# A change to a kernel

A Trainium2 kernel in raw Bass. Each change is traced through the code before it is run; then its result is given, and at the end why.

## The inputs

From the reference program:

~~~python
D_MODEL = 1024
BATCH = 1
SEQ = 512
DEPTH = 1
DEC_BATCH = 1
DEC_SEQ = 64
PAST_LEN = 256
CHUNK = 64
QBLOCK = 128
HEAD_DIM = 64
A_HEADS = 8
A_KV_HEADS = 2
IDX_HEADS = 8
IDX_DIM = 64
B_HEADS = 4
TOPK_MAX = 256
D_FF = -(-8 * D_MODEL // (3 * 256)) * 256
ROPE_THETA = 10000.0
EPS = 1e-6
A_WIDTH = A_HEADS * HEAD_DIM
A_KV_WIDTH = A_KV_HEADS * HEAD_DIM
IDX_Q_WIDTH = IDX_HEADS * IDX_DIM
B_QK_WIDTH = B_HEADS * 2 * HEAD_DIM
B_V_WIDTH = B_HEADS * 2 * HEAD_DIM
IN_SPLITS = (A_WIDTH, A_KV_WIDTH, A_KV_WIDTH, IDX_Q_WIDTH, IDX_DIM, IDX_HEADS,
             B_QK_WIDTH, B_QK_WIDTH, B_V_WIDTH, D_MODEL, D_MODEL)
IN_COLS = sum(IN_SPLITS)
SPLIT_POINTS = tuple(sum(IN_SPLITS[:i + 1]) for i in range(len(IN_SPLITS) - 1))
IDX_SCALE = (IDX_HEADS * IDX_DIM) ** -0.5
ATTN_SCALE = HEAD_DIM ** -0.5
kernel_name = 'hybrid_dsa_diff_stream_encoder_step'
_drawn_inputs = setup_inputs
def setup_inputs(seed: int = 0) -> dict:
    key = jax.random.key(seed)
    ks = jax.random.split(key, 32)
    D = D_MODEL
    def nrm(k, shape, scale):
        return jax.random.normal(k, shape, jnp.float32) * scale
    return {
        'x_prompt': nrm(ks[0], (BATCH, SEQ, D), 1.0),
        'x_sample': nrm(ks[1], (DEC_BATCH, DEC_SEQ, D), 1.0),
        'cache_a_k': nrm(ks[2], (DEPTH, DEC_BATCH, PAST_LEN, A_KV_HEADS, HEAD_DIM), 1.0),
        'cache_a_v': nrm(ks[3], (DEPTH, DEC_BATCH, PAST_LEN, A_KV_HEADS, HEAD_DIM), 1.0),
        'cache_idx_k': nrm(ks[4], (DEPTH, DEC_BATCH, PAST_LEN, IDX_DIM), 1.0),
        'cache_b_k': nrm(ks[5], (DEPTH, DEC_BATCH, PAST_LEN, B_HEADS, 2, HEAD_DIM), 1.0),
        'cache_b_v': nrm(ks[6], (DEPTH, DEC_BATCH, PAST_LEN, B_HEADS, 2 * HEAD_DIM), 1.0),
        'c_prompt': nrm(ks[7], (BATCH, D), 1.0),
        'c_sample': nrm(ks[8], (DEC_BATCH, D), 1.0),
        'w_ada': nrm(ks[9], (DEPTH, D, 6 * D), 0.5 * D ** -0.5),
        'b_ada': nrm(ks[10], (DEPTH, 6 * D), 0.02),
        'g_pre_mix': 1.0 + nrm(ks[11], (DEPTH, D), 0.05),
        'g_post_mix': 1.0 + nrm(ks[12], (DEPTH, D), 0.05),
        'g_pre_ffn': 1.0 + nrm(ks[13], (DEPTH, D), 0.05),
        'g_post_ffn': 1.0 + nrm(ks[14], (DEPTH, D), 0.05),
        'w_in': nrm(ks[15], (DEPTH, D, IN_COLS), D ** -0.5),
        'lam_q1': nrm(ks[16], (DEPTH, HEAD_DIM), 0.1),
        'lam_k1': nrm(ks[17], (DEPTH, HEAD_DIM), 0.1),
        'lam_q2': nrm(ks[18], (DEPTH, HEAD_DIM), 0.1),
        'lam_k2': nrm(ks[19], (DEPTH, HEAD_DIM), 0.1),
        'w_o_a': nrm(ks[20], (DEPTH, A_WIDTH, D), A_WIDTH ** -0.5),
        'w_o_b': nrm(ks[21], (DEPTH, B_V_WIDTH, D), B_V_WIDTH ** -0.5),
        'w_out': nrm(ks[22], (DEPTH, D, D), D ** -0.5),
        'w_gate': nrm(ks[23], (DEPTH, D, D_FF), D ** -0.5),
        'w_up': nrm(ks[24], (DEPTH, D, D_FF), D ** -0.5),
        'w_down': nrm(ks[25], (DEPTH, D_FF, D), D_FF ** -0.5),
    }
def setup_inputs(seed=0):
    import zlib
    import numpy as np
    out = dict(_drawn_inputs(seed))
    spreads = {}
    factors = {'g_post_mix': 3.707, 'g_pre_ffn': 2.902, 'g_post_ffn': 3.882}
    for name, (base, spread) in spreads.items():
        noise = np.random.default_rng([zlib.crc32(name.encode()), seed]).standard_normal(out[name].shape)
        drawn = base * np.exp(spread * noise) if base else spread * noise
        out[name] = __import__('jax').numpy.asarray(drawn.astype(out[name].dtype))
    for name, factor in factors.items():
        out[name] = (out[name] * factor).astype(out[name].dtype)
    return out
~~~

## The kernel

This version passes the check below. Parts that the changes do not touch are left out, as marked.

~~~python
import math
from contextlib import ExitStack
import numpy as np
import concourse.bass as bass
from concourse import mybir
F32 = mybir.dt.float32
F32R = mybir.dt.float32r
ALU = mybir.AluOpType
ACT = mybir.ActivationFunctionType
AX = mybir.AxisListType
P = 128
D = 1024
KC = D // P
NS, NP_ = 64, 512
T = NS + NP_
# ... lines 16 to 43 left out
MBOFF = [sum(NKEY[:i]) for i in range(5)]
NG = 8
# ... lines 46 to 55 stand in the diff
RES_ORDER = (0, 1, 3, 2, 4, 6, 5, 7)
def plan():
    ch = [("ada", n, q) for n in range(4) for q in range(4)]
# ... lines 59 to 70 stand in the diff
C_GU = C_OUT + KC
C_DN = C_GU + 2 * FC
AT = {c: i for i, c in enumerate(CH)}
IN_RING = [i for i, c in enumerate(CH) if c[0] != "v"]
# ... lines 75 to 78 left out
KT_AT = {c: i for i, c in enumerate(KTILES)}
N_KI = ROPE_AT[("qi", 3)] + 1
def ring(c):
    return RING_AT[c] if c < C_OUT else c - KC
# ... lines 83 to 85 left out
def slot(c):
    return ring(c) % RING
def raw_slot(c):
    return (c - N_ADA0) % RAW
def split_after(c):
    r = ring(c)
    last = [IN_RING[i] if i < len(IN_RING) else i + KC for i in (r + RING - 1, r + RING)]
    return range(last[0] + 1, last[1] + 1)
def schedule():
# ... lines 95 to 107 left out
        topk(5)
    c = AT[("kb", 0)]
# ... lines 110 to 117 stand in the diff
        for i, u in enumerate(periods):
            for k in range(KC * i // n, KC * (i + 1) // n):
# ... lines 120 to 137 stand in the diff
        if u < NU:
            s += [("qk", u)]
        if 0 < u <= NU:
# ... lines 141 to 149 left out
        for part, half in ((fill[u][:cut], 0), (fill[u][cut:], 1)):
# ... lines 151 to 166 left out
def build(nc, a, o):
    with ExitStack() as ctx:
# ... lines 169 to 182 left out
        cstat, _ = sb("cstat", [P, KC * 4 + P - 4], F32R)
        cs4 = cstat[:, 0:KC * 4].rearrange("p (k f) -> p k f", f=4)
        row, _ = sb("row", [P, 512])
        ident, _ = sb("ident", [P, P])
        ones, _ = sb("ones", [P, P])
        ada, _ = sb("ada", [P, 48, 2])
# ... lines 189 to 207 left out
        t4, _ = sb("t4", [P, 4, 4])
# ... lines 209 to 229 left out
        oT, _ = sb("oT", [P, KC, T], F32, A0)
# ... lines 231 to 258 left out
        acc0, n = sb("acc0", [P, T], F32, n)
# ... lines 260 to 266 left out
        oth, n = sb("oth", [P, KC, T], F32R, n)
        assert n <= off_q0
        gate0, n = sb("gate0", [P, 2, T], F32, off_q0)
        otl, n = sb("otl", [P, KC, T], F32R, n)
        mt, n = sb("mt", [P, T], F32, n)
        gate1, n = sb("gate1", [P, 2, T], F32, n)
        gates = (gate0, gate1)
# ... lines 274 to 294 left out
        pj = [pb("pj0", [P, 2, 512]), pb("pj1", [P, 2, 512])]
        lg = pb("lg", [P, 2, 512])
        tb = pb("tb", [P, 512])
        pvb = pb("pvb", [P, 512])
        def sem(name):
            return ctx.enter_context(nc.semaphore(name))
# ... lines 301 to 310 left out
        w_hi = sem("w_hi")
        w_lo = sem("w_lo")
        w_lo_dve = sem("w_lo_dve")
        wv_lo = sem("wv_lo")
        ada_used = sem("ada_used")
        down_used = sem("down_used")
        pj_full = sem("pj_full")
        pj_act = sem("pj_act")
# ... lines 319 to 325 stand in the diff
        dve = sem("dve")
        ix_full, ix_relu, ix_acc = sem("ix_full"), sem("ix_relu"), sem("ix_acc")
        lam_dots, lam_exp = sem("lam_dots"), sem("lam_exp")
        qk_ready, mx_ready, e_ready, p_ready = sem("qk_ready"), sem("mx_ready"), sem("e_ready"), sem("p_ready")
        tr_ready, pt_ready, pt_used, o_ready = (sem("tr_ready"), sem("pt_ready"), sem("pt_used"),
                                                sem("o_ready"))
        on_rms, on_ready = sem("on_rms"), sem("on_ready")
        ot_hi, ot_lo = sem("ot_hi"), sem("ot_lo")
        m_ready, m_hi, m_lo = sem("m_ready"), sem("m_hi"), sem("m_lo")
        ysq_ready, acc_ready, acc_zero = sem("ysq_ready"), sem("acc_ready"), sem("acc_zero")
        y_ready, y_scaled, yr_ready = sem("y_ready"), sem("y_scaled"), sem("yr_ready")
        x1_dve, x1_pool, gg_ready = sem("x1_dve"), sem("x1_pool"), sem("gg_ready")
        f_hi, f_lo = sem("f_hi"), sem("f_lo")
        SCHED = schedule()
        takers = []
        tile_of = {}
        def tile(who, *names):
            for name in names:
# ... lines 344 to 350 stand in the diff
            if s[0] == "end":
# ... lines 352 to 359 stand in the diff
            if d + 1 < KC:
                tile("A", AT[("ga", d + 1)])
                if d == 0:
                    tile("D", ("otr", 3))
                tile("A", AT[("gb", d + 1)])
            tile("D", ("oa", d))
            tile("D", ("ob", d))
        T_OUT = len(takers)
        takers += ["A"] * KC
        tile_of["stat1"] = len(takers); takers.append("A")
        tile_of["stat2"] = len(takers); takers.append("A")
        T_GU = len(takers)
        takers += ["A", "D"] * FC
# ... lines 373 to 378 stand in the diff
            if n >= 2:
                who = takers[n - 2]
                pe.wait_ge(pj_act if who == "A" else pj_dve, taken(n - 2, who))
        SPANS = ((1, 0, NS), (0, NS, T))
        def two(ap):
# ... lines 384 to 394 stand in the diff
                eng.wait_ge(w_lo, lo_count(c))
        def wait_raw(eng, c):
            if c < N_ADA0:
                eng.wait_ge(raw0_in[c % RAW0], 16 * (c // RAW0 + 1))
            else:
                eng.wait_ge(raw_in[raw_slot(c)], 16 * ((c - N_ADA0) // RAW + 1))
        def raw_of(c):
            return raw0[:, c % RAW0, :] if c < N_ADA0 else raw[:, raw_slot(c), :]
        def wait_used(eng, c, turns=None, chunks=0):
# ... lines 404 to 413 left out
            elif CH[c][0] == "ada":
                eng.wait_ge(ada_used, sum(x[0] == "ada" for x in CH[:c + 1]))
                return
            elif CH[c][0] == "wo":
# ... lines 418 to 424 stand in the diff
        def wait_x1(eng, n, kc):
            if kc in RES_POOL:
                eng.wait_ge(x1_pool, n * len(RES_POOL) + RES_POOL.index(kc) + 1)
            else:
                eng.wait_ge(x1_dve, n * len(RES_DVE) + RES_DVE.index(kc) + 1)
# ... lines 430 to 437 left out
            return t[:, 0, :], t[:, 1, :]
        def rope_dst_free(eng, c):
# ... lines 440 to 446 stand in the diff
                if j >= 2:
                    eng.wait_ge(qk_ready, 5 * (j - 1))
            elif name == "ka":
                eng.wait_ge(qk_ready, 15)
            elif name == "qa":
                eng.wait_ge(qk_ready, 5 * (3 + j))
# ... lines 453 to 532 left out
        def _(act):
# ... lines 534 to 541 left out
            def hi_after(c):
                for x in split_after(c):
                    hi(x)
# ... lines 545 to 548 left out
            act.activation(cs4[:, :, 0:2], cf[:, :, :], ACT.Copy).then_inc(c_hi, 1)
            for c in range(RING):
# ... lines 551 to 562 stand in the diff
            for c in range(N_ADA0 - 2):
                if c == X_AFTER - RING + 1:
                    act.wait_ge(x_in, 32)
                    for kc in range(KC):
                        act.activation(sq0[:, kc, :], xt[:, kc, :], ACT.Square).then_inc(sq_ready, 1)
# ... lines 568 to 574 stand in the diff
            for kc in range(KC):
                act.wait_ge(hf_ready, kc + 1)
                act.activation(hh[:, kc, :], hf0[:, kc % 3, :], ACT.Copy).then_inc(h_hi, 1)
# ... lines 578 to 580 left out
                hi(c)
            act.wait_ge(lam_dots, 1)
# ... lines 583 to 589 stand in the diff
                    act.wait_ge(rope_o, r)
                act.activation(two(z[:, :]), pj_view(n), ACT.Copy).then_inc(pj_act, 1)
            def rope_split(c):
                name = CH[c]
# ... lines 594 to 596 left out
                if name in KT_AT:
# ... lines 598 to 601 left out
                    for m in range(2):
                        ins = act.activation(dst[:, 0, m, :], ro[:, r % 2, :], ACT.Copy, scale=hmask[:, m:m + 1])
                    ins.then_inc(rope_hi, 1)
                else:
# ... lines 606 to 612 stand in the diff
                   .then_inc(pj_act, 1)
            ix = 0
            sets = 0
            for s in SCHED:
                if s[0] == "end":
                    c = s[1]
                    if CH[c] in ROPE_AT:
                        rope_evac(c)
                    else:
                        gate(*CH[c])
# ... lines 623 to 635 stand in the diff
                    act.wait_ge(pj_act, taken(tile_of[("v", t)], "A"))
                    if t == 0:
# ... lines 638 to 671 left out
            for kc in (0, 1, 2, 4, 5, 6, 7, 3):
                if kc == 3:
                    gate("ga", 1)
                    hi_after(AT[("ga", 1)])
# ... lines 676 to 691 stand in the diff
            for d in range(KC):
                if d < KC - 1:
                    y_tile(T_OUT + d, d, sq1)
                    hi_after(C_OUT + d)
                else:
                    y_tile(T_OUT + d, d, sq1)
            rms(tile_of["stat1"], rms1, 1)
# ... lines 699 to 704 left out
            for kc in range(KC):
                act.wait_ge(hf_ready, KC + kc + 1)
                act.activation(hh2[:, kc, :], hf1[:, kc, :], ACT.Copy).then_inc(h_hi, 1)
            def hi_down(d, k):
                act.wait_ge(down_in[k], 16 * (d + 1))
                wait_used(act, C_DN + 2 * d + k - 2)
                act.activation(dhi[k][:, :], rawd[:, k, :], ACT.Copy).then_inc(w_hi, 1)
# ... lines 712 to 718 stand in the diff
                    if t == FC - 1:
                        hi_down(0, 0)
                    for k in range(2):
                        c = C_GU + 2 * t + k + RING
                        if c < C_DN:
                            act.wait_ge(raw_in[raw_slot(c)], i * 32 + 16 * ((c - N_ADA0) // RAW + 1))
                            wait_used(act, c - RING, i, 6)
                            act.activation(whi[:, slot(c), :], raw[:, raw_slot(c), :], ACT.Copy).then_inc(w_hi, 1)
# ... lines 727 to 742 left out
        def _(pool):
            pool.memset(cstat[:, :].bitcast(F32), 0.0).then_inc(consts, 1)
            pool.memset(ones[:, :], 1.0).then_inc(consts, 1)
            pool.memset(eps[:, :], EPS).then_inc(consts, 1)
            def lo(c):
                wait_raw(pool, c)
                pool.wait_ge(w_hi, c + 1)
                slot_free(pool, c)
                dst, h, src = wlo[:, slot(c), :], whi[:, slot(c), :], raw_of(c)
# ... lines 752 to 758 stand in the diff
            for kc in range(2, KC):
                pool.wait_ge(sq_ready, kc + 1)
                pool.wait_ge(acc_ready, kc - 1)
                pool.tensor_tensor(acc0[:, :], acc0[:, :], sq0[:, kc, :], ALU.add).then_inc(acc_ready, 1)
            pool.wait_ge(rstd_ready, 1)
            for kc in range(KC):
                pool.tensor_tensor(xt[:, kc, :], xt[:, kc, :], rstd0[:, :], ALU.mult).then_inc(xr_pool, 1)
# ... lines 766 to 777 left out
            for c in (N_ADA0 - 2, N_ADA0 - 1):
                lo_after(c)
            pool.wait_ge(trig_in, 32)
# ... lines 781 to 786 stand in the diff
                        if r >= 1:
                            pool.wait_ge(rope_o, r)
                        pool.tensor_tensor(zc[:, :], z[:, :], cos[:, :], ALU.mult).then_inc(zc_ready, 1)
                        pool.wait_ge(zs_ready, 2 * (r + 1))
                        pool.wait_ge(zc_ready, r + 1)
                        if r >= 2:
                            pool.wait_ge(rope_hi, r - 1)
                            pool.wait_ge(rope_lo, r - 1)
# ... lines 795 to 810 stand in the diff
            pool.wait_ge(ada_done, 12)
# ... lines 812 to 850 left out
            def gu_lo(i, t0, n_tiles):
                for t in range(t0, t0 + n_tiles):
                    for k in range(2):
                        c = C_GU + 2 * t + k + RING
                        if c < C_DN:
                            pool.wait_ge(raw_in[raw_slot(c)], i * 32 + 16 * ((c - N_ADA0) // RAW + 1))
                            pool.wait_ge(w_hi, i * 6 + (c + 1))
                            wait_used(pool, c - RING, i, 6)
                            pool.tensor_tensor(wlo[:, slot(c), :], raw[:, raw_slot(c), :],
                                               whi[:, slot(c), :].bitcast(F32), ALU.subtract).then_inc(w_lo, 1)
            gu_lo(0, 0, 1)
# ... lines 862 to 868 stand in the diff
                pool.wait_ge(down_in[k], 16 * (d + 1))
                pool.wait_ge(w_hi, C_DN + 2 * d + k + 1)
                wait_used(pool, C_DN + 2 * d + k - 2)
                pool.tensor_tensor(dlo[k][:, :], rawd[:, k, :], dhi[k][:, :].bitcast(F32), ALU.subtract)\
# ... lines 873 to 883 left out
        def _(v):
            chain = [0]
            def link(ins):
                chain[0] += 1
                ins.then_inc(dve, 1)
                v.wait_ge(dve, chain[0])
            v.wait_ge(consts, 3)
# ... lines 891 to 900 stand in the diff
            def lo(c):
                wait_raw(v, c)
                v.wait_ge(w_hi, c + 1)
                v.tensor_tensor(wlo[:, slot(c), :], raw_of(c), whi[:, slot(c), :].bitcast(F32), ALU.subtract)\
                 .then_inc(w_lo_dve, 1)
# ... lines 906 to 908 left out
            link(v.tensor_tensor(lamv[:, 0:2, :], lamv[:, 0:2, :], lamv[:, 2:4, :], ALU.mult))
            v.tensor_reduce(lam[:, 0:2], lamv[:, 0:2, :], AX.X, ALU.add).then_inc(lam_dots, 1)
            for c in range(N_ADA0 - 1):
                if c + RING < N_ADA0:
# ... lines 913 to 919 stand in the diff
            v.wait_ge(ada_done, 4)
            def gain_scale(n, sc):
                for w in range(2):
                    v.scalar_tensor_tensor(out=gs[:, n, :, w], in0=ada[:, sc:sc + KC, w], scalar=1.0,
                                           in1=gains[:, 2 * n, :], op0=ALU.add, op1=ALU.mult).then_inc(mod_ready, 1)
# ... lines 925 to 936 left out
            def v_lo_after(c):
                for x in split_after(c):
                    if x < C_OUT and CH[x][0] == "v":
# ... lines 940 to 945 stand in the diff
            t1 = mb[:, MBOFF[1]:MBOFF[1] + NKEY[1]]
            link(v.memset(t1, 0.0))
            link(v.memset(mb[0:64, MBOFF[1] + 64:MBOFF[1] + P], NEG))
            v.wait_ge(trig_in, 32)
            def rope(c):
                r = ROPE_AT[CH[c]]
                v.wait_ge(pj_act, taken(tile_of[c], "A"))
# ... lines 953 to 956 left out
            def rope_lo_part(c):
# ... lines 958 to 960 left out
                if name in KT_AT:
                    dst = kz_of(name)
                    for m in range(2):
                        ins = v.scalar_tensor_tensor(out=dst[:, 1, m, :], in0=ro[:, r % 2, :], scalar=hmask[:, m:m + 1],
                                                     in1=dst[:, 0, m, :].bitcast(F32), op0=ALU.mult, op1=ALU.subtract)
                    ins.then_inc(rope_lo, 1)
                else:
                    qh, ql = q_of(name)
# ... lines 969 to 975 stand in the diff
            for s in SCHED:
                if s[0] == "end":
# ... lines 978 to 987 stand in the diff
                    t = s[1]
                    v.wait_ge(pj_act, taken(tile_of[("v", t)], "A"))
                    link(v.tensor_scalar(wis[:, t, :], vt[:, 2 if t == 0 else 2 + t, VW:VWI], IDX_SCALE, None, ALU.mult))
# ... lines 991 to 1032 left out
                elif s[0] == "comb":
# ... lines 1034 to 1039 left out
                    if diff:
                        link(v.scalar_tensor_tensor(out=nlr[:, u:u + 1], in0=esum[:, u, 0:1], scalar=lam[:, 2:3],
                                                    in1=rsum[:, u, 1:2], op0=ALU.mult, op1=ALU.mult))
                        ins = v.scalar_tensor_tensor(out=e0, in0=e1_, scalar=nlr[:, u:u + 1], in1=e0, op0=ALU.mult,
# ... lines 1044 to 1051 left out
                elif s[0] == "pv":
# ... lines 1053 to 1055 left out
                    if diff:
                        if u == 0:
                            v.wait_ge(ix_full, 32)
                        link(v.tensor_scalar(ob[:, u, :], pvb[:, 0:P], rsum[:, u, 0:1], None, ALU.mult))
                        v.tensor_tensor_reduce(out=on[:, :], in0=ob[:, u, :], in1=ob[:, u, :], scale=1.0, scalar=0.0,
                                               op0=ALU.mult, op1=ALU.add, accum_out=osq[:, u:u + 1]).then_inc(o_ready, 1)
# ... lines 1062 to 1068 stand in the diff
                        ins.then_inc(o_ready, 1)
                elif s[0] == "bscale":
                    v.wait_ge(on_rms, 1)
                    link(v.reciprocal(orms[:, :], orms[:, :]))
                    link(v.tensor_scalar(orms[:, :], orms[:, :], 1.0 - LAM_INIT, None, ALU.mult))
                    for h in range(4):
                        for t in range(5):
# ... lines 1076 to 1105 stand in the diff
                    if i < len(RES_DVE):
                        kc = RES_DVE[i]
                        v.tensor_tensor(ymix[:, kc, :], ymix[:, kc, :], rstd[:, :], ALU.mult).then_inc(dve, 1)
                        chain[0] += 1
                    if i:
                        kc = RES_DVE[i - 1]
                        v.wait_ge(dve, chain[0] - (1 if i < len(RES_DVE) else 0))
                        v.tensor_tensor(x1[:, kc, :], ymix[:, kc, :], x[:, kc, :], ALU.add).then_inc(x1_dve, 1)
            v.wait_ge(pj_act, taken(tile_of["stat1"], "A"))
# ... lines 1115 to 1122 left out
            for kc in range(-2, KC):
                if (own := next(turn, None)) is not None:
                    v.tensor_tensor(xr1[:, own, :], x1[:, own, :], rstd2[:, :], ALU.mult).then_inc(xr_dve, 1)
                if kc >= 0:
                    modulated_lo(1, hf1[:, kc, :], hh2, hl2, kc)
# ... lines 1128 to 1134 stand in the diff
                    v.tensor_tensor(two(ft[:, :]), pj_view(n + 1), two(sg[:, :]), ALU.mult).then_inc(pj_dve, 1)
                    v.wait_ge(pj_dve, i * 3 + taken(n + 1, "D"))
                    v.wait_ge(f_hi, i * 3 + (t + 1))
                    at_ = bass.ds(i * 3 + t, 1)
                    v.tensor_tensor(fl[:, at_, :].rearrange("p a n -> p (a n)"), ft[:, :],
                                    fh[:, at_, :].rearrange("p a n -> p (a n)").bitcast(F32), ALU.subtract).then_inc(f_lo, 1)
# ... lines 1141 to 1143 left out
            v.wait_ge(pj_act, taken(tile_of["stat3"], "A"))
# ... lines 1145 to 1148 left out
        def _(pe):
            mm = pe.matmul
            pe.wait_ge(consts, 2)
# ... lines 1152 to 1173 stand in the diff
                    pe.wait_ge(*waits[i])
                    for h in range(2):
                        ins = mm(pj[tile % 2][:, h, 0:HALF], ones[:, :], x[:, h * HALF:(h + 1) * HALF], start=(i == 0),
                                 stop=(i == len(blocks_) - 1))
                ins.then_inc(pj_full, 1)
            def blocks(c, tile, kcs, xh, xl, first, last):
                for kc in kcs:
                    b = kc * P
                    for w, x in ((whi, xh), (whi, xl), (wlo, xh)):
                        for h in range(2):
                            ins = mm(pj[tile % 2][:, h, 0:HALF], w[:, slot(c), b:b + P], x[:, kc, h * HALF:(h + 1) * HALF],
                                     start=(kc == first and w is whi and x is xh),
                                     stop=(kc == last and w is wlo))
                return ins
            for c in range(N_ADA0):
# ... lines 1189 to 1198 stand in the diff
                if dst >= 4:
                    pe.wait_ge(on_ready, src + 1)
# ... lines 1201 to 1205 left out
                ins.then_inc(pj_full, 1)
# ... lines 1207 to 1209 left out
            for s in SCHED:
                if s[0] == "part":
# ... lines 1212 to 1215 left out
                    for kc in range(k0, k1):
                        if c == N_ADA0:
                            pe.wait_ge(h_lo, kc + 1)
# ... lines 1219 to 1228 stand in the diff
                    wait_lo(pe, AT[("v", KC - 1)])
                elif s[0] == "v":
# ... lines 1231 to 1277 left out
                elif s[0] == "pv":
# ... lines 1279 to 1284 left out
                    for m in range(1 if diff else 2):
# ... lines 1286 to 1289 left out
                        for b in range(NBLK[t]):
                            ins = mm(pvb[:, at_:at_ + P], pt[:, n % 3, b * P:(b + 1) * P],
# ... lines 1292 to 1305 stand in the diff
                    tile = tile_of[(name, d)]
                    pj_free(pe, tile)
# ... lines 1308 to 1313 stand in the diff
                pj_free(pe, tile)
                for kc in range(KC):
                    if d == 0:
                        pe.wait_ge(m_lo, kc + 1)
                    ins = blocks(C_OUT + d, tile, [kc], mh, ml, 0, KC - 1)
                ins.then_inc(pj_full, 1)
            stat(tile_of["stat1"], [acc1, sq1[:, KC - 1, :]], [(acc_ready, 2 * (KC - 1)), (ysq_ready, KC)])
# ... lines 1321 to 1327 left out
                        pe.wait_ge(pj_act if who == "A" else pj_dve, i * 3 + taken(tile - 2, who))
# ... lines 1329 to 1383 left out
def kernel(**inputs):
# ... lines 1385 to 1445 left out
    kb = _np.stack([k[KT_AT[("kb", h)]] for h in range(4)], axis=1)
    res = [y[NS:].reshape(1, NP_, D), y[:NS].reshape(1, NS, D)]
    for rows, v in ((slice(NS, T), vp), (slice(0, NS), vs)):
# ... lines 1449 to 1453 left out
~~~

## The check

Each version is built for the chip and then run in the instruction-level simulator with its race detector on. The run must end, and the outputs must be finite and agree with the reference within bounds. A version can fail by a data race, a semaphore race, a deadlock, NaN or inf, wrong values, a read of memory that it has not written, or a refusal by the build. The simulator fills memory that was never written with NaN and refuses most reads of bytes that still belong to an earlier tile.

## Change 1, to the kernel above

~~~diff
--- before.py
+++ after.py
@@ -46,10 +46,10 @@
 NU = NG * 5
 RING, RAW, RAW0 = 3, 3, 7
 X_AFTER = 4
-C_STAT0 = 8
+C_STAT0 = 7
 N_ADA0 = 16
 def group_chunks(g):
-    return {0: [("kb", 1), ("qb", 1)], 1: [("kb", 2), ("qb", 2)], 2: [("kb", 3), ("qb", 3)],
+    return {0: [("qb", 1)], 1: [("kb", 2), ("qb", 2)], 2: [("kb", 3), ("qb", 3)],
             3: [("ka", 0), ("qa", 0)], 4: [("qa", 1)], 5: [("qa", 2)], 6: [("qa", 3)], 7: [("ga", 0)]}[g]
 RES_POOL = (2, 5)
 RES_DVE = (0, 1, 3, 4, 6, 7)
@@ -59,12 +59,14 @@
     ch += [("ki", 0)]
     for j in range(4):
         ch += [("v", 2 * j), ("v", 2 * j + 1), ("qi", j)]
-    ch += [("kb", 0), ("qb", 0)] + [("ada", 4, q) for q in range(4)]
+    ch += [("kb", 0), ("qb", 0), ("kb", 1)]
     for g in range(NG):
-        ch += group_chunks(g) + ([("ada", 5 + g, q) for q in range(4)] if g < 7 else [])
+        ch += group_chunks(g)
     ch += [("gb", 0)]
     for d in range(KC):
-        ch += ([("ga", d + 1), ("gb", d + 1)] if d + 1 < KC else []) + [("wo", d)]
+        for n, name in enumerate(("ga", "gb")):
+            ch += ([(name, d + 1)] if d + 1 < KC else []) + [("ada", 4 + d, 2 * n), ("ada", 4 + d, 2 * n + 1)]
+        ch += [("wo", d)]
     return ch
 CH = plan()
 C_OUT = len(CH)
@@ -110,8 +112,9 @@
     s += [("part", c, 0, KC), ("end", c), ("split", c)]
     topk(3)
     c = AT[("qb", 0)]
-    ada = [("ada", AT[("ada", 4, q)]) for q in range(4)]
-    s += [("part", c, 0, KC), ("end", c)] + ada[:2] + [("split", c)] + ada[2:] + [("adarow", 4)]
+    s += [("part", c, 0, KC), ("end", c), ("split", c)]
+    c = AT[("kb", 1)]
+    s += [("part", c, 0, KC), ("end", c), ("split", c)]
     fill = {u: [] for u in range(NU + 3)}
     def spread(c, periods):
         n = len(periods)
@@ -120,18 +123,14 @@
                 fill[u] += [("part", c, k, k + 1)] + ([("end", c)] if k == KC - 1 else [])
     for g in range(7):
         u = 5 * g
-        for i, c in enumerate(group_chunks(g)):
-            spread(AT[c], (u, u + 1, u + 2) if g > 3 else (u, u + 1) if i == 0 else (u + 2, u + 3))
-        ada = [("ada", AT[("ada", 5 + g, q)]) for q in range(4)]
-        if g < 4:
-            fill[u + 4] += ada
+        chunks = [AT[c] for c in group_chunks(g)]
+        if len(chunks) == 1:
+            spread(chunks[0], (u, u + 1, u + 2))
         else:
-            fill[u + 3] += ada[:2]
-            fill[u + 4] += ada[2:]
+            spread(chunks[0], (u, u + 1))
+            spread(chunks[1], (u + 2, u + 3))
     spread(AT[("ga", 0)], (35, 36, 37))
     spread(AT[("gb", 0)], (39, 40, 41, 42))
-    for g in range(7):
-        fill[5 * g + 5].insert(1, ("adarow", 5 + g))
     waiting = []
     for u in range(NU + 3):
         cut = (len(fill[u]) + 1) // 2
@@ -319,7 +318,7 @@
         pj_dve = sem("pj_dve")
         consts = sem("consts")
         c_silu, c_hi, c_lo = sem("c_silu"), sem("c_hi"), sem("c_lo")
-        ada_sb, ada_done = sem("ada_sb"), sem("ada_done")
+        ada_sb, ada_cols, ada_done = sem("ada_sb"), sem("ada_cols"), sem("ada_done")
         sq_ready, rstd_ready, xr_dve, xr_pool = sem("sq_ready"), sem("rstd_ready"), sem("xr_dve"), sem("xr_pool")
         hf_ready, h_hi, h_lo = sem("hf_ready"), sem("h_hi"), sem("h_lo")
         mod_ready, zs_ready, zc_ready, rope_o, rope_hi, rope_lo = sem("mod_ready"), sem("zs_ready"), sem("zc_ready"), sem("rope_o"), sem("rope_hi"), sem("rope_lo")
@@ -344,7 +343,7 @@
                 tile_of[name] = len(takers)
             takers.append(who)
         for n in range(N_ADA0 // 4):
-            if n == C_STAT0 // 4:
+            if n == (C_STAT0 + 1) // 4:
                 tile("A", "stat0")
             tile("D", ("ada", n))
         for s in SCHED:
@@ -352,8 +351,6 @@
                 tile("A", s[1])
             elif s[0] == "v":
                 tile("A", ("v", s[1]))
-            elif s[0] == "adarow":
-                tile("D", ("ada", s[1]))
             elif s[0] == "otr":
                 tile("D", ("otr", s[2]))
         for d in range(KC):
@@ -373,6 +370,8 @@
         T_DN = len(takers)
         takers += ["A"] * KC
         tile_of["stat3"] = len(takers); takers.append("A")
+        def full(n):
+            return n + 1 - sum(tile_of[("ada", k)] <= n for k in range(N_ADA0 // 4))
         def taken(n, who):
             return takers[:n + 1].count(who)
         def pj_free(pe, n):
@@ -384,11 +383,13 @@
             return ap.rearrange("p (a b) -> p a b", a=2)
         def pj_view(n):
             return pj[n % 2][:, :, 0:HALF]
+        def ada_tile(n):
+            return pj[tile_of[("ada", n)] % 2] if n < N_ADA0 // 4 else lg
         def lo_count(c):
-            return ring(c) + 1 - N_ADA0
+            return sum(x[0] not in ("ada", "v") for x in CH[:c + 1]) + max(c + 1 - C_OUT, 0)
         def wait_lo(eng, c):
-            if c < N_ADA0:
-                eng.wait_ge(w_lo_dve, c + 1)
+            if c < C_OUT and CH[c][0] == "ada":
+                eng.wait_ge(w_lo_dve, 4 * CH[c][1] + CH[c][2] + 1)
             elif c < C_OUT and CH[c][0] == "v":
                 eng.wait_ge(wv_lo, CH[c][1] + 1)
             else:
@@ -418,7 +419,7 @@
                 tile = tile_of[("ob", CH[c][1])]
             else:
                 tile = tile_of[c]
-            eng.wait_ge(pj_full, tile + 1 if turns is None else turns * chunks + (tile + 1))
+            eng.wait_ge(pj_full, full(tile) if turns is None else turns * chunks + full(tile))
         def slot_free(eng, c):
             if ring(c) >= RING:
                 wait_used(eng, ring_before(c))
@@ -440,7 +441,7 @@
             name, j = c
             if name == "kb":
                 if j < 2:
-                    eng.wait_ge(pj_full, tile_of[("v", 1)] + 1)
+                    eng.wait_ge(pj_full, full(tile_of[("v", 1)]))
                 else:
                     eng.wait_ge(qk_ready, 5 * (j - 1))
             elif name == "qb":
@@ -551,12 +552,11 @@
                 hi(c)
             def rows(n):
                 act.wait_ge(ada_used, 4 * (n + 1))
-                tile = tile_of[("ada", n)]
                 if n:
-                    act.wait_ge(pj_full, tile_of[("ada", n - 1)] + 1)
-                act.activation(row[0:4, :], pj[tile % 2][0:4, 0, :], ACT.Copy).then_inc(ada_sb, 1)
+                    act.wait_ge(ada_cols, n)
+                act.activation(row[0:4, :], ada_tile(n)[0:4, 0, :], ACT.Copy).then_inc(ada_sb, 1)
             def rms(tile, dst, n):
-                act.wait_ge(pj_full, tile + 1)
+                act.wait_ge(pj_full, full(tile))
                 act.wait_ge(consts, 3)
                 act.activation(two(dst[:, :]), pj_view(tile), ACT.Sqrt, bias=eps[:, 0:1], scale=1.0 / D)\
                    .then_inc(pj_act, 1)
@@ -568,7 +568,7 @@
                 hi_after(c)
                 if c % 4 == 3:
                     rows(c // 4)
-                if c == C_STAT0:
+                if c == C_STAT0 - 1:
                     rms(tile_of["stat0"], rms0, 0)
             rows(N_ADA0 // 4 - 1)
             ahead = [*split_after(N_ADA0 - 2), *split_after(N_ADA0 - 1)]
@@ -583,7 +583,7 @@
             act.activation(lam[:, 0:2], lam[:, 0:2], ACT.Exp).then_inc(lam_exp, 1)
             def rope_evac(c):
                 n, r = tile_of[c], ROPE_AT[CH[c]]
-                act.wait_ge(pj_full, n + 1)
+                act.wait_ge(pj_full, full(n))
                 if r == 0:
                     act.wait_ge(h_lo, KC)
                 if r >= 1:
@@ -606,7 +606,7 @@
                     act.activation(q_of(name)[0], ro[:, r % 2, PAST:KEYS], ACT.Copy).then_inc(rope_hi, 1)
             def gate(name, d):
                 n = tile_of[AT[(name, d)]]
-                act.wait_ge(pj_full, n + 1)
+                act.wait_ge(pj_full, full(n))
                 if d >= 2:
                     act.wait_ge(m_ready, d - 1)
                 act.activation(two(gates[d % 2][:, 0 if name == "ga" else 1, :]), pj_view(n), ACT.Sigmoid)\
@@ -623,13 +623,9 @@
                     hi_after(c)
                 elif s[0] == "split":
                     rope_split(s[1])
-                elif s[0] == "ada":
-                    hi_after(s[1])
-                elif s[0] == "adarow":
-                    rows(s[1])
                 elif s[0] == "v":
                     t = s[1]
-                    act.wait_ge(pj_full, tile_of[("v", t)] + 1)
+                    act.wait_ge(pj_full, full(tile_of[("v", t)]))
                     blk = 2 if t == 0 else 2 + t
                     act.activation(two(vt[:, blk, :]), pj[tile_of[("v", t)] % 2][:, :, 0:VH], ACT.Copy)\
                        .then_inc(pj_act, 1)
@@ -676,16 +672,18 @@
                     act.wait_ge(pj_dve, taken(tile_of[("otr", 3)], "D"))
                 act.activation(oth[:, kc, :], oT[:, kc, :], ACT.Copy).then_inc(ot_hi, 1)
             for d in range(KC):
-                if d + 1 < KC:
-                    for name in ("ga", "gb"):
-                        if d or name == "gb":
-                            gate(name, d + 1)
-                            hi_after(AT[(name, d + 1)])
+                for i, name in enumerate(("ga", "gb")):
+                    if d + 1 < KC and (d or i):
+                        gate(name, d + 1)
+                        hi_after(AT[(name, d + 1)])
+                    for q in (2 * i, 2 * i + 1):
+                        hi_after(AT[("ada", 4 + d, q)])
+                rows(4 + d)
                 act.wait_ge(m_ready, d + 1)
                 act.activation(mh[:, d, :], mt[:, :], ACT.Copy).then_inc(m_hi, 1)
                 hi_after(AT[("wo", d)])
             def y_tile(n, d, sq):
-                act.wait_ge(pj_full, n + 1)
+                act.wait_ge(pj_full, full(n))
                 act.activation(two(sq[:, d, :]), pj_view(n), ACT.Square).then_inc(ysq_ready, 1)
                 act.activation(two(ymix[:, d, :]), pj_view(n), ACT.Copy).then_inc(pj_act, 1)
             act.activation(scratch[:, 0:1], eps[:, 0:1], ACT.Sqrt)
@@ -712,7 +710,7 @@
             def gu(i, t0, n_tiles):
                 for t in range(t0, t0 + n_tiles):
                     n = T_GU + 2 * t
-                    act.wait_ge(pj_full, i * 6 + (n + 1))
+                    act.wait_ge(pj_full, i * 6 + full(n))
                     if t:
                         act.wait_ge(pj_dve, i * 3 + taken(n - 1, "D"))
                     act.activation(two(sg[:, :]), pj_view(n), ACT.Silu).then_inc(pj_act, 1)
@@ -752,7 +750,7 @@
                 pool.tensor_tensor(dst, src, h.bitcast(F32), ALU.subtract).then_inc(w_lo, 1)
             def lo_after(c):
                 for x in split_after(c):
-                    if x >= C_OUT or CH[x][0] != "v":
+                    if x >= C_OUT or CH[x][0] not in ("v", "ada"):
                         lo(x)
             pool.wait_ge(sq_ready, 2)
             pool.tensor_tensor(acc0[:, :], sq0[:, 0, :], sq0[:, 1, :], ALU.add).then_inc(acc_ready, 1)
@@ -781,6 +779,7 @@
             for s in SCHED:
                 if s[0] == "end":
                     c = s[1]
+                    lo_after(c)
                     if CH[c] in ROPE_AT:
                         r = ROPE_AT[CH[c]]
                         pool.wait_ge(pj_act, taken(tile_of[c], "A"))
@@ -795,16 +794,15 @@
                             if ROPES[r - 2] in KT_AT:
                                 pool.wait_ge(k_out[KT_AT[ROPES[r - 2]]], 16)
                         pool.tensor_tensor(ro[:, r % 2, PAST:KEYS], zc[:, :], zs[:, :], ALU.add).then_inc(rope_o, 1)
-                    lo_after(c)
-                elif s[0] == "ada":
-                    lo_after(s[1])
                 elif s[0] == "v" and s[1] == 1:
                     pool.wait_ge(pj_act, taken(tile_of[("v", 1)], "A"))
                     pool.dma_start(o["v_p"], vt[:, 3:7, 0:VW]).then_inc(vp_out, 16)
             for d in range(KC):
-                if d + 1 < KC:
-                    lo_after(AT[("ga", d + 1)])
-                    lo_after(AT[("gb", d + 1)])
+                for i, name in enumerate(("ga", "gb")):
+                    if d + 1 < KC:
+                        lo_after(AT[(name, d + 1)])
+                    for q in (2 * i, 2 * i + 1):
+                        lo_after(AT[("ada", 4 + d, q)])
                 pool.wait_ge(m_hi, d + 1)
                 pool.tensor_tensor(ml[:, d, :], mt[:, :], mh[:, d, :].bitcast(F32), ALU.subtract).then_inc(m_lo, 1)
                 lo_after(AT[("wo", d)])
@@ -862,7 +860,7 @@
             with pool.Fori(0, FC // 3 - 1) as i:
                 gu_lo(i, 1, 3)
             gu_lo(0, FC - 3, 3)
-            pool.wait_ge(pj_full, tile_of["stat1"] + 1)
+            pool.wait_ge(pj_full, full(tile_of["stat1"]))
             pool.memset(acc2[:, :], 0.0).then_inc(acc_zero, 1)
             pool.wait_ge(acc_zero, 2)
             def lo_down(d, k):
@@ -891,10 +889,13 @@
             v.wait_ge(c_hi, 1)
             v.tensor_tensor(cs4[:, :, 2:4], cf[:, :, :], cs4[:, :, 0:2].bitcast(F32), ALU.subtract).then_inc(c_lo, 1)
             def ada_columns(n):
-                tile = tile_of[("ada", n)]
-                v.wait_ge(pj_full, tile + 1)
-                v.tensor_copy(t4[:, :, :], pj[tile % 2][:, 1, 0:16].rearrange("p (a b) -> p a b", a=4)).then_inc(pj_dve, 1)
-                v.wait_ge(pj_dve, taken(tile, "D"))
+                v.wait_ge(ada_cols, n + 1)
+                ins = v.tensor_copy(t4[:, :, :], ada_tile(n)[:, 1, 0:16].rearrange("p (a b) -> p a b", a=4))
+                if n < N_ADA0 // 4:
+                    ins.then_inc(pj_dve, 1)
+                    v.wait_ge(pj_dve, taken(tile_of[("ada", n)], "D"))
+                else:
+                    link(ins)
                 dst = ada[:, 4 * n:4 * n + 4, :]
                 link(v.tensor_tensor(dst, t4[:, :, 0:2], t4[:, :, 2:4], ALU.add))
                 v.tensor_tensor(dst, dst, bada[:, 4 * n:4 * n + 4, :], ALU.add).then_inc(ada_done, 1)
@@ -913,7 +914,7 @@
                     lo(c + RING)
                 if c % 4 == 3:
                     ada_columns(c // 4)
-                if c == C_STAT0:
+                if c == C_STAT0 - 1:
                     v.wait_ge(pj_act, taken(tile_of["stat0"], "A"))
                     v.reciprocal(rstd0[:, :], rms0[:, :]).then_inc(rstd_ready, 1)
             ada_columns(3)
@@ -940,6 +941,10 @@
                         v_lo(CH[x][1])
             v_lo_after(N_ADA0 - 2)
             v_lo_after(N_ADA0 - 1)
+            def ada_lo_after(c):
+                for x in split_after(c):
+                    if x < C_OUT and CH[x][0] == "ada":
+                        lo(x)
             v.wait_ge(lam_exp, 1)
             link(v.tensor_tensor(lam[:, 2:3], lam[:, 0:1], lam[:, 1:2], ALU.subtract))
             link(v.tensor_scalar(lam[:, 2:3], lam[:, 2:3], -1.0, -LAM_INIT, ALU.mult, ALU.add))
@@ -969,7 +974,7 @@
                     v.tensor_tensor(ql, ro[:, r % 2, PAST:KEYS], qh.bitcast(F32), ALU.subtract).then_inc(rope_lo, 1)
             def take_out(j):
                 tile = tile_of[("otr", j)]
-                v.wait_ge(pj_full, tile + 1)
+                v.wait_ge(pj_full, full(tile))
                 v.tensor_copy(oT[:, j, NS:T], pj[tile % 2][:, 0, :])
                 v.tensor_copy(oT[:, j, 0:NS], pj[tile % 2][:, 1, 0:NS]).then_inc(pj_dve, 1)
             ix = 0
@@ -978,10 +983,9 @@
                     if CH[s[1]] in ROPE_AT:
                         rope(s[1])
                     v_lo_after(s[1])
+                    ada_lo_after(s[1])
                 elif s[0] == "split":
                     rope_lo_part(s[1])
-                elif s[0] == "adarow":
-                    ada_columns(s[1])
                 elif s[0] == "otr":
                     take_out(s[2])
                 elif s[0] == "v":
@@ -1062,7 +1066,7 @@
                         v.wait_ge(o_ready, u + 1)
                     else:
                         if u == 20:
-                            v.wait_ge(pj_full, tile_of[("otr", 7)] + 1)
+                            v.wait_ge(pj_full, full(tile_of[("otr", 7)]))
                         for m in range(2):
                             ins = v.tensor_scalar(ob[:, u - 20, m * HD:m * HD + HD], pvb[:, m * P + m * HD:m * P + m * HD + HD],
                                                   rsum[:, u, m:m + 1], None, ALU.mult)
@@ -1076,30 +1080,37 @@
                             n = 5 * h + t
                             ins = v.tensor_scalar(ob[:, n, :], ob[:, n, :], orms[:, n:n + 1], None, ALU.mult)
                         ins.then_inc(on_ready, 1)
+            for i, kc in enumerate((0, 1, 2, 4, 5, 6, 7, 3)):
+                if kc == 3:
+                    take_out(3)
+                v.wait_ge(ot_hi, i + 1)
+                v.tensor_tensor(otl[:, kc, :], oT[:, kc, :], oth[:, kc, :].bitcast(F32), ALU.subtract).then_inc(ot_lo, 1)
+            for d in range(KC):
+                for i, name in enumerate(("ga", "gb")):
+                    if d + 1 < KC:
+                        ada_lo_after(AT[(name, d + 1)])
+                    for q in (2 * i, 2 * i + 1):
+                        ada_lo_after(AT[("ada", 4 + d, q)])
+                n = tile_of[("oa", d)]
+                v.wait_ge(pj_full, full(n))
+                v.wait_ge(pj_act, taken(tile_of[AT[("gb", d)]], "A"))
+                ga, gb = gates[d % 2][:, 0, :], gates[d % 2][:, 1, :]
+                v.tensor_tensor(two(ga), pj_view(n), two(ga), ALU.mult).then_inc(pj_dve, 1)
+                v.wait_ge(pj_full, full(n + 1))
+                v.tensor_tensor(two(gb), pj_view(n + 1), two(gb), ALU.mult).then_inc(pj_dve, 1)
+                v.wait_ge(pj_dve, taken(n + 1, "D"))
+                if d:
+                    v.wait_ge(m_hi, d)
+                    v.wait_ge(m_lo, d)
+                v.tensor_tensor(mt[:, :], ga, gb, ALU.add).then_inc(m_ready, 1)
+                ada_columns(4 + d)
+                ada_lo_after(AT[("wo", d)])
             v.wait_ge(ada_done, 12)
             gain_scale(1, 4 * KC)
             for n, gt in ((0, 2), (1, 5)):
                 for w in range(2):
                     v.tensor_tensor(gg[:, n, :, w], ada[:, gt * KC:gt * KC + KC, w], gains[:, 2 * n + 1, :],
                                     ALU.mult).then_inc(gg_ready, 1)
-            for i, kc in enumerate((0, 1, 2, 4, 5, 6, 7, 3)):
-                if kc == 3:
-                    take_out(3)
-                v.wait_ge(ot_hi, i + 1)
-                v.tensor_tensor(otl[:, kc, :], oT[:, kc, :], oth[:, kc, :].bitcast(F32), ALU.subtract).then_inc(ot_lo, 1)
-            for d in range(KC):
-                n = tile_of[("oa", d)]
-                v.wait_ge(pj_full, n + 1)
-                v.wait_ge(pj_act, taken(tile_of[AT[("gb", d)]], "A"))
-                ga, gb = gates[d % 2][:, 0, :], gates[d % 2][:, 1, :]
-                v.tensor_tensor(two(ga), pj_view(n), two(ga), ALU.mult).then_inc(pj_dve, 1)
-                v.wait_ge(pj_full, n + 2)
-                v.tensor_tensor(two(gb), pj_view(n + 1), two(gb), ALU.mult).then_inc(pj_dve, 1)
-                v.wait_ge(pj_dve, taken(n + 1, "D"))
-                if d:
-                    v.wait_ge(m_hi, d)
-                    v.wait_ge(m_lo, d)
-                v.tensor_tensor(mt[:, :], ga, gb, ALU.add).then_inc(m_ready, 1)
             def residual(n, rstd, x):
                 v.wait_ge(y_scaled, (n + 1) * KC)
                 for i in range(len(RES_DVE) + 1):
@@ -1128,7 +1139,7 @@
             def ffn(i, t0, n_tiles):
                 for t in range(t0, t0 + n_tiles):
                     n = T_GU + 2 * t
-                    v.wait_ge(pj_full, i * 6 + (n + 2))
+                    v.wait_ge(pj_full, i * 6 + full(n + 1))
                     v.wait_ge(pj_act, i * 3 + taken(n, "A"))
                     if t:
                         v.wait_ge(f_lo, i * 3 + t)
@@ -1152,22 +1163,24 @@
             pe.wait_ge(c_lo, 1)
             def ada_chunk(c):
                 _, n, q = CH[c]
-                tile = tile_of[("ada", n)]
                 wait_lo(pe, c)
-                if q == 0:
-                    pj_free(pe, tile)
+                if q == 0 and n < N_ADA0 // 4:
+                    pj_free(pe, tile_of[("ada", n)])
+                elif q == 0 and n == N_ADA0 // 4:
+                    pe.wait_ge(e_ready, NU)
+                elif q == 0:
+                    pe.wait_ge(ada_done, n)
                 for k in range(2):
                     kc = 2 * q + k
                     for w, part in ((whi, 0), (wlo, 1)):
-                        ins = mm(pj[tile % 2][:, 0, :], cstat[:, 4 * kc:4 * kc + P], w[:, slot(c), k * 512:(k + 1) * 512],
+                        ins = mm(ada_tile(n)[:, 0, :], cstat[:, 4 * kc:4 * kc + P], w[:, slot(c), k * 512:(k + 1) * 512],
                                  start=(kc == 0 and part == 0), stop=(kc == KC - 1 and part == 1))
                 ins.then_inc(ada_used, 1)
             def ada_rows(n):
-                tile = tile_of[("ada", n)]
                 pe.wait_ge(ada_sb, n + 1)
                 for k in range(4):
-                    ins = pe.transpose(pj[tile % 2][:, 1, 4 * k:4 * k + 4], row[0:4, k * P:(k + 1) * P], ident[0:4, 0:4])
-                ins.then_inc(pj_full, 1)
+                    ins = pe.transpose(ada_tile(n)[:, 1, 4 * k:4 * k + 4], row[0:4, k * P:(k + 1) * P], ident[0:4, 0:4])
+                ins.then_inc(ada_cols, 1)
             def stat(tile, blocks_, waits):
                 pj_free(pe, tile)
                 for i, x in enumerate(blocks_):
@@ -1189,10 +1202,10 @@
                 ada_chunk(c)
                 if c == 3:
                     pe.wait_ge(misc_in, 16 * 5)
+                if c == C_STAT0:
+                    stat(tile_of["stat0"], [acc0], [(acc_ready, KC - 1)])
                 if c % 4 == 3:
                     ada_rows(c // 4)
-                if c == C_STAT0:
-                    stat(tile_of["stat0"], [acc0], [(acc_ready, KC - 1)])
             def outputs(src, dst):
                 tile = tile_of[("otr", dst)]
                 pj_free(pe, tile)
@@ -1219,10 +1232,6 @@
                         ins = blocks(c, tile_of[c], [kc], hh, hl, 0, KC - 1)
                         if kc == KC - 1:
                             ins.then_inc(pj_full, 1)
-                elif s[0] == "ada":
-                    ada_chunk(s[1])
-                elif s[0] == "adarow":
-                    ada_rows(s[1])
                 elif s[0] == "otr":
                     outputs(s[1], s[2])
                 elif s[0] == "vload":
@@ -1292,14 +1301,16 @@
                                      vt[:, VBLK[t] + b, col:col + P], start=(b == 0), stop=(b == NBLK[t] - 1))
                         ins.then_inc(pt_used, 1)
             for d in range(KC):
-                if d + 1 < KC:
-                    for name in ("ga", "gb"):
+                for i, name in enumerate(("ga", "gb")):
+                    if d + 1 < KC:
                         c = AT[(name, d + 1)]
                         wait_lo(pe, c)
                         pj_free(pe, tile_of[c])
                         blocks(c, tile_of[c], range(KC), hh, hl, 0, KC - 1).then_inc(pj_full, 1)
                         if d == 0 and name == "ga":
                             outputs(3, 3)
+                    for q in (2 * i, 2 * i + 1):
+                        ada_chunk(AT[("ada", 4 + d, q)])
                 c = AT[("wo", d)]
                 wait_lo(pe, c)
                 for i, name in enumerate(("oa", "ob")):
@@ -1308,6 +1319,8 @@
                     if d == 0:
                         pe.wait_ge(ot_lo, KC)
                     blocks(c, tile, range(4 * i, 4 * i + 4), oth, otl, 4 * i, 4 * i + 3).then_inc(pj_full, 1)
+                    if i == 0:
+                        ada_rows(4 + d)
             for d in range(KC):
                 tile = T_OUT + d
                 wait_lo(pe, C_OUT + d)
~~~

### Trace

1. Hunks in diff order.
 - `C_STAT0` 8→7; `group_chunks(0)` loses `("kb", 1)`.
 - `plan()`: `kb 1` follows `qb 0`; ada groups 4..11 move into the `ga/gb/wo` tail.
 - `schedule()`: `kb 1` part/end/split before the units; `ada` and `adarow` entries go; fills re-spread.
 - New semaphore `ada_cols`. Tiles: `stat0` before ada tile 2, no tile for ada n>=4; `full(n)` recounts `pj_full`; `ada_tile(n)` is `lg` for n>=4.
 - `lo_count`, `wait_lo`: all ada lows count on `w_lo_dve`.
 - `pj_full` waits pass through `full`.
 - ACT: `rows` waits `ada_cols`; rms at c==6; tail rows and highs.
 - Pool: skips ada lows; `lo_after(c)` precedes rope; tail order.
 - DVE: `ada_columns`, `ada_lo_after`, tail; `gain_scale(1)` and `gg` after the tail.
 - PE: ada into `lg`, `ada_rows` increments `ada_cols`, stat0 before rows, tail order.

2. Opening tiles. `(7+1)//4 = 2` gives ada0=0, ada1=1, stat0=2, ada2=3, ada3=4. PE order is chunks 0..3, rows(0), chunks 4..7, stat, rows(1), chunk 8. Does stat overwrite ada1? Stat uses `pj[0]`, ada1 uses `pj[1]`. `pj_free(2)` waits for taker D of tile 0, `pj_dve` 1, from `ada_columns(0)` at DVE c=3. Tile 3 waits `pj_dve` 2, tile 4 waits `pj_act` 1. Closed.

3. Can ACT stall at c=6 in `rms`? `full(2) = 3 - 2 = 1`, met by stat. Stat follows chunk 7, whose high and low were split at c=4. `acc_ready` 7 needs squares issued at c=2. DVE at c=6 waits `pj_act` 1. ACT then runs rows(1) at c=7, which needs `ada_used` 8 and `ada_cols` 1, both already produced. PE's `pe.wait_ge(ada_sb, n + 1)` follows stat, so no cycle.

4. `full` elsewhere. Only ada tiles 0,1,3,4 stop incrementing `pj_full`; for n>=4 the offset is a constant 4. FFN turns use `i * 6 + full(n)`, six increments per turn as before. Waits and increments agree.

5. Low counts. Old value at c>=C_OUT was c-8+1-16. New value is (C_OUT-8-48)+c+1-C_OUT = c+1-56: the 32 late ada lows left Pool. Ada waits are `4n+q+1`, and plan order is q 0,1 then 2,3 for each n, increasing. One engine supplies each semaphore: DVE `w_lo_dve`, Pool `w_lo`. Closed.

6. DVE's `lo(c)` has no `slot_free`. Could it overwrite `wlo` that PE still reads? It waits `w_hi` c+1. The printed ACT `hi_down` and `gu` highs take `wait_used` before writing; the body of `hi` itself is left out, but it must free the same slot in `whi`, whose last PE reader is the same chunk whose final matmul increments the used counter. The ordering then carries to DVE.

7. Which calls split the late ada chunks? The sequence is ga0, gb0, ga1, a4q0, a4q1, gb1, a4q2, a4q3, wo0, ga2, a5q0. At ring distance 3: end(ga0) splits a4q0, end(gb0) a4q1, ga1 gb1, a4q0 a4q2, a4q1 a4q3, gb1 wo0, a4q2 ga2, a4q3 a5q0, wo0 a5q1. ACT, Pool and DVE each call the matching `after` for all of these. ACT's ga1 call sits in the `kc == 3` step before the tail; for d=0,i=0 it then makes only the q calls. No chunk is skipped or doubled.

8. Tail d=0. PE: ga1, outputs(3,3), a4q0, a4q1, gb1, a4q2, a4q3, oa0, rows(4), ob0. DVE must pass the low of a5q0 before taking oa0. That needs ACT's high of a5q0, whose slot predecessor a4q3 PE runs before wo0; ACT has not yet waited for `m_ready`. ACT `rows(4)` needs `ada_used` 20 and `ada_cols` 4. PE's rows(4) gets `ada_sb` 5, then ob0 needs tile gb1 taken by ACT. DVE makes `m_ready` 1, then `ada_columns(4)`, then the low of a5q1, whose high ACT does after `m_hi`. No cycle.

9. d=1 and the last trip. At a5q0 PE waits `ada_done` 5, given by columns(4). ga2 needs oa0 taken and gb2 needs ob0 taken; both are. At d=7 no gates remain: a11q0 splits q3, q1 splits wo7, q2 the first output chunk, q3 the second, wo7 the third. `split_after` at the border gives range(C_OUT, C_OUT+1). Rows(11) wait `ada_used` 48 and `ada_cols` 11. Closed.

10. Is `lg` free when a4q0 writes it? `pe.wait_ge(e_ready, NU)` follows 40 units. The producing line is left out, but PE has by then passed the transposes and value products of unit 39, which depend on its exponentials. Later groups wait `ada_done` n, after DVE read bank 1; ACT's bank 0 read precedes `ada_sb`, hence `ada_cols`, hence DVE. ACT reads bank 0 only after `ada_used`, and PE's transposes wait `ada_sb`. The Trainium skill's PSUM page makes any two engines on one bank and quadrant a collision; these waits exclude it. Interleaved groups lie in other banks, so `start` at kc 0 clears none of the ada bits.

11. Buffers `row` and `t4`. ACT rewrites `row` after `ada_cols` n, the completion of the previous transposes. DVE writes `t4` after its earlier reads were linked on `dve`; the copy goes through `link` for n>=4, so the read after it is ordered. `gain_scale(1)` and `gg` wait `ada_done` 12 on DVE after all columns, and Pool's wait on 12 also stands after its tail. Whether `bada` shares bytes with tail tensors is not printed.

12. Earlier `kb 1`. ROPE order stays kb0, qb0, kb1, qb1. Its destination wait, `full(tile_of[("v", 1)])`, is the one kb0 uses. `ro` halves alternate under Pool's `rope_hi`, `rope_lo` and `k_out` waits. `qb 1` is finished over units 0..2, before unit 5 reads it.

13. Pool's `lo_after(c)` before rope: can ACT need this rope first? ACT's end does `rope_evac(c)`, waiting, of the ropes, only for the earlier one, then `hi_after(c)`; its `split` comes later. DVE's rope waits `pj_act` before its lows. If the load queue placed the `k_out` store of c ahead of the load of x, Pool would stall for ever; that code is left out. The slot of x was split before PE consumed c, so an early load is natural, but this remains the chief doubt.

14. No printed line yields a fault. The riskiest new access is the ada accumulation in `lg`, closed by `e_ready` NU and by `pe.wait_ge(ada_done, n)`. Residual risk lies in the unseen load queue and aliases. The forecast is a pass.

Verdict before the run: it passes the check (chance of passing: 79 in 100).

### Result

The version passed the check.

## Why change 1 passed

A near version deadlocked:

~~~text
DeadlockException: Deadlock detected!
simulate(): machine quiescent with 22 timeline(s) still parked — deadlock:
  core 0 I-1780: parked on SemWait { wait: SyncWait { sync_type: semaphore, id: 150, ant_name: Some("rstd_ready"), wait_mode: sem_ge_imm, wait_value: Some(1), wait_reg: None }, receive_overhead_ns: 35 }
  core 0 I-183: parked on SemWait { wait: SyncWait { sync_type: semaphore, id: 134, ant_name: Some("w_lo"), wait_mode: sem_ge_imm, wait_value: Some(1), wait_reg: None }, receive_overhead_ns: 0 }
[cut]
~~~

From that version to this one:

~~~diff
--- before.py
+++ after.py
@@ -1203,8 +1203,8 @@
                 if c == 3:
                     pe.wait_ge(misc_in, 16 * 5)
+                if c == C_STAT0:
+                    stat(tile_of["stat0"], [acc0], [(acc_ready, KC - 1)])
                 if c % 4 == 3:
                     ada_rows(c // 4)
-                if c == C_STAT0:
-                    stat(tile_of["stat0"], [acc0], [(acc_ready, KC - 1)])
             def outputs(src, dst):
                 tile = tile_of[("otr", dst)]
~~~

The place that could most easily have broken is the opening, where `C_STAT0` is 7 and both `stat` and `ada_rows(1)` fall on PE's trip c = 7.

ACT issues `rms` at c = 6 and `rows(1)` at c = 7. `rms` waits for `pj_full` to reach `full(2)` = 3 - 2 = 1, and only `stat` raises it that early. `rows(1)` raises `ada_sb` to 2, for which PE's `ada_rows(1)` waits. Here PE issues `stat(tile_of["stat0"], ...)` before `ada_rows(c // 4)`, so ACT passes `rms` and then feeds the transposes.

The near version has those two blocks swapped. PE waits for `ada_sb` 2 ahead of `stat`, while ACT waits for `pj_full` 1 ahead of `rows(1)`, so neither moves. DVE then never gets `pj_act` 1 and never raises `rstd_ready`. The message shows a wait parked on `rstd_ready` at 1, which fits Pool's `pool.wait_ge(rstd_ready, 1)`. The wait on `w_lo` at 1 likely follows, since Pool's low splits come later. The cut message names neither wait of the cycle.

The rule comes from the code: each engine's waits are met in program order. With `C_STAT0` = 8 the kernel before the change had `ada_rows(1)` at c = 7 and `stat` at c = 8, matching ACT's order, so the swapped order did no harm there.

The trace in hindsight. The forecast was right. Step 3 decided it: it set ACT's `rms` at c = 6 against PE's order and closed on "`pe.wait_ge(ada_sb, n + 1)` follows stat", the exact order the near version reverses. Step 2 laid out the same order with tile numbers that recount correctly.

Step 14 names the `lg` accumulation as the riskiest access, but the near run shows that the stat order is at least as fragile.

Steps 6, 10, 11 and 13 rest partly on left-out lines: the body of `hi`, the producer of `e_ready`, the bytes of `bada` and the load queue. The pass settles those doubts for the simulator: no deadlock from Pool's earlier `lo_after(c)`, no race on `wlo` or `lg`, and no overwritten `bada`. It settles nothing about the chip.

To carry over. When a change moves one engine's step onto the same loop trip as another blocking step, compare the order of the two with the order in which the partner engine waits and signals, including trips shifted by one such as `C_STAT0 - 1`.
